# Deferring the last vector step of each seven-product block in the first matmul phase, with the block-end work that follows it

A Trainium2 kernel in Tile, reviewed for correctness before it was run.

## The reference

~~~python
import numpy as np
def setup_inputs():
    batch, seq, dim, hidden = 16, 256, 512, 2048
    return {
        "x": np.random.randn(batch, seq, dim).astype(np.float32),
        "w1": np.random.randn(dim, hidden * 2).astype(np.float32),
        "w2": np.random.randn(hidden, dim).astype(np.float32),
    }
def reference(x: np.ndarray, w1: np.ndarray, w2: np.ndarray) -> np.ndarray:
    h = x @ w1
    gate, value = np.split(h, 2, axis=-1)
    h = np.maximum(gate, 0) * value
    return (h @ w2).astype(np.float32)
import numpy as _np_drawn
_drawn = setup_inputs
def setup_inputs():
    _np_drawn.random.seed(210056761)
    return _drawn()
~~~

## The kernel before

This version passed the check below.

~~~python
from contextlib import ExitStack
import concourse.bass as bass
import concourse.tile as tile
from concourse import bass_utils, mybir
from concourse._compat import with_exitstack
from concourse.masks import make_identity
dt = mybir.dt
F32, F32R, F16 = dt.float32, dt.float32r, dt.float16
ADD, SUB = mybir.AluOpType.add, mybir.AluOpType.subtract
MAX, MULT = mybir.AluOpType.max, mybir.AluOpType.mult
LE, GE, LT, ABS_MAX = (getattr(mybir.AluOpType, n) for n in ("is_le", "is_ge", "is_lt", "abs_max"))
COPY, SQUARE = mybir.ActivationFunctionType.Copy, mybir.ActivationFunctionType.Square
ENG = mybir.EngineType
P = 128
TH = 512
PERIOD = 7
NWARM = 8
NFILL = 2
NPLAIN = 4
HIGH, LOW = 512.0, 32.0
GS = 2.0 ** -19
SLOT = {"P1": 0, "P5": 1, "P2": 3, "P6": 4, "P3": 5, "P7": 9, "P4": 13}
HALF = 256
NHC = 8
@with_exitstack
def kernel_body(ctx: ExitStack, tc: tile.TileContext, x, w1, w2, out):
    nc = tc.nc
    x2 = x.flatten_outer_dims()
    out2 = out.flatten_outer_dims()
    flagpool = ctx.enter_context(tc.tile_pool(name="flagpool", bufs=1))
    flag = flagpool.tile([1, 1], dt.int32, name="flag")
    with ExitStack() as fast:
        unfit = fast_way(fast, tc, x2, w1, w2, out2, flag)
    with tc.If(unfit > 0, label="general"):
        with ExitStack() as general:
            general_way(general, tc, x2, w1, w2, out2)
def general_way(ctx, tc, x2, w1, w2, out2):
    nc = tc.nc
    T, D = x2.shape
    H, DO = w2.shape
    NK, NH = D // P, H // P
    wp = ctx.enter_context(tc.tile_pool(name="g_w", bufs=1))
    xp = ctx.enter_context(tc.tile_pool(name="g_x", bufs=2))
    ps = ctx.enter_context(tc.tile_pool(name="g_ps", bufs=2, space=bass.MemoryType.PSUM))
    ident = wp.tile([P, P], F32, name="g_ident")
    make_identity(nc, ident)
    w1_sb = wp.tile([P, NK, 2 * H], F32R, name="g_w1")
    w2_sb = wp.tile([P, NH, DO], F32R, name="g_w2")
    for k in range(NK):
        for j in range(0, 2 * H, 1024):
            t = xp.tile([P, 1024], F32, name="g_t", tag="g_t")
            nc.sync.dma_start(out=t, in_=w1[k * P:(k + 1) * P, j:j + 1024])
            nc.vector.tensor_copy(out=w1_sb[:, k, j:j + 1024], in_=t)
    for h in range(NH):
        t = xp.tile([P, DO], F32, name="g_t", tag="g_t")
        nc.sync.dma_start(out=t, in_=w2[h * P:(h + 1) * P, :])
        nc.vector.tensor_copy(out=w2_sb[:, h], in_=t)
    for c in range(T // TH):
        xt = xp.tile([P, NK, TH], F32R, name="g_xt", tag="g_xt")
        for b in range(TH // P):
            t = xp.tile([P, D], F32, name="g_t", tag="g_t")
            nc.sync.dma_start(out=t, in_=x2[c * TH + b * P:c * TH + (b + 1) * P, :])
            for k in range(NK):
                p = ps.tile([P, TH], F32, name="g_p", tag="g_p")
                nc.tensor.transpose(p[:, :P], t[:, k * P:(k + 1) * P], ident)
                nc.vector.tensor_copy(out=xt[:, k, b * P:(b + 1) * P], in_=p[:, :P])
        g = xp.tile([P, NH, TH], F32R, name="g_g", tag="g_g", bufs=1)
        for h in range(NH):
            gate = ps.tile([P, TH], F32, name="g_p", tag="g_p")
            value = ps.tile([P, TH], F32, name="g_q", tag="g_q")
            for p, j in ((gate, h * P), (value, H + h * P)):
                for k in range(NK):
                    nc.tensor.matmul(p, w1_sb[:, k, j:j + P], xt[:, k, :], start=k == 0, stop=k == NK - 1)
            v = xp.tile([P, TH], F32, name="g_v", tag="g_v")
            nc.vector.tensor_copy(out=v, in_=value)
            nc.vector.scalar_tensor_tensor(out=g[:, h], in0=gate, scalar=0.0, in1=v, op0=MAX, op1=MULT)
        for b in range(TH // P):
            p = ps.tile([P, TH], F32, name="g_p", tag="g_p")
            for h in range(NH):
                nc.tensor.matmul(p[:, :DO], g[:, h, b * P:(b + 1) * P], w2_sb[:, h], start=h == 0, stop=h == NH - 1)
            o = xp.tile([P, DO], F32, name="g_o", tag="g_o")
            nc.vector.tensor_copy(out=o, in_=p[:, :DO])
            nc.sync.dma_start(out=out2[c * TH + b * P:c * TH + (b + 1) * P, :], in_=o)
def fast_way(ctx, tc, x2, w1, w2, out2, flag):
    nc = tc.nc
    T, D = x2.shape
    _, J = w1.shape
    H, DO = w2.shape
    SET = 2 * TH
    NS = T // SET
    NJ = H // P
    NP = NJ // 2
    NB = TH // P
    ctx.enter_context(tc.manual_schedule(engines={ENG.PE, ENG.DVE, ENG.Activation, ENG.Pool, ENG.SP}))
    wpool = ctx.enter_context(tc.tile_pool(name="wpool", bufs=1))
    xpool = ctx.enter_context(tc.tile_pool(name="xpool", bufs=1))
    gpool = ctx.enter_context(tc.tile_pool(name="gpool", bufs=1))
    tmp = ctx.enter_context(tc.tile_pool(name="tmp", bufs=4))
    dpool = ctx.enter_context(tc.tile_pool(name="dpool", bufs=1, space=bass.MemoryType.DRAM))
    psx = ctx.enter_context(tc.tile_pool(name="psx", bufs=3, space=bass.MemoryType.PSUM))
    psy = ctx.enter_context(tc.tile_pool(name="psy", bufs=3, space=bass.MemoryType.PSUM))
    psw = ctx.enter_context(tc.tile_pool(name="psw", bufs=2, space=bass.MemoryType.PSUM))
    w1_v = w1.rearrange("(e p) (g j) -> p e g j", p=P, g=2)
    w2_v = w2.rearrange("(hc p) n -> p hc n", p=P)
    x_v = x2.rearrange("(s b p) d -> s p b d", p=P, b=2 * NB)
    out_v = out2.rearrange("(s h b p) n -> s h b p n", p=P, b=NB, h=2)
    CHUNKS = ((0, 2), (2, 2), (4, 2), (6, 2), (8, 4), (12, 4))
    place = {jb + i: (c, i) for c, (jb, n) in enumerate(CHUNKS) for i in range(n)}
    wr = [wpool.tile([P, 4, 2, n * P], F16, name=f"wr{c}") for c, (_, n) in enumerate(CHUNKS)]
    wt = [wpool.tile([P, 4, 2, n * P], F16, name=f"wt{c}") for c, (_, n) in enumerate(CHUNKS)]
    w2_h = [wpool.tile([P, NJ, HALF], F16, name=f"w2_{i}") for i in range(2)]
    v_12 = wpool.tile([P, NJ, HALF], F16, name="v_12")
    v_t = {n: wpool.tile([P, NHC, HALF], F16, name=f"v_{n}") for n in ("T1", "T4")}
    v_t.update(T3=v_12[:, :NHC], T2=v_12[:, NHC:])
    x16 = {s: dpool.tile([SET, D], F16, name=f"x16_{s}") for s in range(1, NS)}
    NX = 2 * 2 * NB * NS
    NW = NX + 2 * NP
    st = wpool.tile([P, NW + NJ // 2], F32, name="st")
    def W(name, jb, n=1):
        c, i = place[jb]
        raw = {"B11": (0, 0), "B21": (2, 0), "B12": (0, 1), "B22": (2, 1)}
        js = slice(i * P, (i + n) * P)
        if name in raw:
            e, g = raw[name]
            return wr[c][:, e:e + 2, g, js]
        return wt[c][:, int(name[1]) - 1, :, js]
    V = {f"B{k + 1}{n + 1}": w2_h[n][:, k * NHC:(k + 1) * NHC] for k in range(2) for n in range(2)}
    V.update(v_t)
    TURNS = (("T1", "B12", "B11", ADD), ("T2", "B22", "T1", ADD), ("T3", "B22", "B12", ADD), ("T4", "B21", "T2", ADD))
    def w1_ops(eng, jb, n):
        for t in TURNS:
            w1_one(eng, jb, n, *t)
    def w1_one(eng, jb, n, m, a, b, o):
        eng.tensor_tensor(W(m, jb, n), W(a, jb, n), W(b, jb, n), op=o)
    def add_w2(m, v):
        nc.gpsimd.dma_start(out=V[m], in_=V[v], accum_op=ADD)
    warm = tmp.tile([P, 2, TH], F32, name="warm", tag="tmp")
    warm_b = warm.rearrange("p a t -> p (a t)").bitcast(F16)
    nc.vector.memset(warm[:, 0, :HALF], 0.0)
    ident = {t: wpool.tile([P, P], t, name=f"ident{k}") for k, t in enumerate((F32, F16))}
    gate = wpool.tile([P, 1], F32, name="gate")
    def idle(n):
        for _ in range(n):
            t = psy.tile([P, TH], F32, name="Y", tag="Y")
            nc.tensor.matmul(t, warm_b[:, :P], warm_b[:, :TH], start=True, stop=True)
    def x_tiles():
        o = {f"A{h}": xpool.tile([P, 4, TH], F16, name=f"x_A{h}") for h in (1, 2)}
        for h in (1, 2):
            for k in (1, 2):
                o[f"A{h}{k}"] = o[f"A{h}"][:, 2 * k - 2:2 * k]
        for n in ("S1", "S2", "S3", "S4"):
            o[n] = xpool.tile([P, 2, TH], F16, name=f"x_{n}")
        return o
    SUMS = (("S1", "A21", "A22", SUB), ("S2", "S1", "A11", SUB), ("S4", "A12", "S2", ADD), ("S3", "A11", "A21", SUB))
    def look(t, at, of):
        sq = tmp.tile([P, 1024], F16, name="sq", tag="sq", bufs=1)
        sq = sq[:, :of] if len(t.shape) == 2 else sq[:, :of].rearrange("p (a b) -> p a b", a=t.shape[1])
        nc.scalar.activation(sq, t, SQUARE, scale=(P / of) ** 0.5, accum_out=st[:, at:at + 1])
    WX = {"P1": ("B11", "A11"), "P2": ("B21", "A12"), "P3": ("B22", "S4"), "P4": ("T4", "A22"),
          "P5": ("T1", "S1"), "P6": ("T2", "S2"), "P7": ("T3", "S3")}
    class Block:
        def __init__(self, xo, g, jb):
            self.xo, self.g, self.jb = xo, g, jb
        def mm(self, name, ps, fresh):
            wn, xn = WX[name]
            for b in range(2):
                nc.tensor.matmul(ps, W(wn, self.jb)[:, b], self.xo[xn][:, b, :],
                                 start=fresh and b == 0, stop=b == 1, skip_group_check=True)
        def P1(self):
            self.X = psx.tile([P, TH], F32, name="X", tag="X")
            self.mm("P1", self.X, True)
            self.Y = psy.tile([P, TH], F32, name="Y", tag="Y")
            nc.scalar.copy(out=self.Y, in_=self.X)
        def P5(self):
            self.W = psw.tile([P, TH], F32, name="W", tag="W")
            self.mm("P5", self.W, True)
            pu = tmp.tile([P, 2, TH], F32, name="pu", tag="tmp")
            self.p5, self.u2 = pu[:, 0], pu[:, 1]
            nc.scalar.activation(self.p5, self.W, COPY, scale=GS)
        def P2(self):
            self.mm("P2", self.X, False)
        def P6(self):
            self.mm("P6", self.Y, False)
            nc.scalar.activation(self.u2, self.Y, COPY, scale=-GS)
        def P3(self):
            self.mm("P3", self.W, False)
            cc = tmp.tile([P, 2, TH], F32, name="cc", tag="tmp")
            self.c12, self.c22 = cc[:, 0], cc[:, 1]
            nc.vector.scalar_tensor_tensor(out=self.c12, in0=self.W, scalar=GS, in1=self.u2, op0=MULT, op1=ADD)
            nc.vector.scalar_tensor_tensor(out=self.g[:, self.jb, :TH], in0=self.X, scalar=0.0,
                                           in1=self.c12, op0=MAX, op1=MULT)
        def P7(self):
            self.mm("P7", self.Y, False)
            nc.vector.scalar_tensor_tensor(out=self.c22, in0=self.Y, scalar=-GS, in1=self.p5, op0=MULT, op1=ADD)
        def P4(self):
            self.mm("P4", self.Y, False)
            nc.vector.scalar_tensor_tensor(out=self.g[:, self.jb, TH:], in0=self.Y, scalar=0.0,
                                           in1=self.c22, op0=MAX, op1=MULT)
    class Plain:
        def __init__(self, g, jb):
            self.g, self.jb = g, jb
        def open_x(self):
            self.X = psx.tile([P, TH], F32, name="X", tag="X")
        def open_w(self):
            self.W = psw.tile([P, TH], F32, name="W", tag="W")
        def mm(self, side, a, q, n=1):
            ts = slice(q * 256, (q + n) * 256)
            ps = self.W if side else self.X
            for e in range(4):
                name = (("B11", "B21"), ("B12", "B22"))[side][e // 2]
                nc.tensor.matmul(ps[:, ts], W(name, self.jb)[:, e % 2], a[:, e, ts], start=e == 0, stop=e == 3,
                                 skip_group_check=True)
        def close(self, h):
            v = tmp.tile([P, 2, TH], F32, name="v", tag="tmp")[:, 0]
            nc.scalar.activation(v, self.W, COPY, scale=GS)
            nc.vector.scalar_tensor_tensor(out=self.g[:, self.jb, h * TH:(h + 1) * TH], in0=self.X, scalar=0.0,
                                           in1=v, op0=MAX, op1=MULT)
    def g_ops(g, gs):
        q = {"A11": g[:, :NHC, :TH], "A12": g[:, NHC:, :TH], "A21": g[:, :NHC, TH:], "A22": g[:, NHC:, TH:]}
        return {**q, **gs}
    def g_sum(eng, go, n, h0, h1):
        for m, i0, i1, op in SUMS:
            if m == n:
                eng.tensor_tensor(go[n][:, h0:h1], go[i0][:, h0:h1], go[i1][:, h0:h1], op=op)
    BESIDE = {}
    def mm2_stream(s, go):
        last = s == NS - 1
        S = {}
        def mm(name, b, ps, fresh):
            vn, gn = WX[name]
            for k in range(NHC):
                nc.tensor.matmul(ps, go[gn][:, k, b * P:(b + 1) * P], V[vn][:, k, :], start=fresh and k == 0,
                                 stop=k == NHC - 1, skip_group_check=True)
                if k < NHC - 1:
                    yield
        def take(pool, nm):
            return pool.tile([P, TH], F32, name=nm, tag=nm)[:, :HALF]
        def step(name, b):
            d = S.setdefault(b, {})
            if name == "P1":
                d["X"] = take(psx, "X")
                yield from mm("P1", b, d["X"], True)
                d["Y"] = take(psy, "Y")
                nc.scalar.copy(out=d["Y"], in_=d["X"])
            elif name == "P5":
                d["W"] = take(psw, "W")
                yield from mm("P5", b, d["W"], True)
                t = tmp.tile([P, 2, TH], F32, name="pv", tag="tmp")
                d["pu"], d["o2"] = t[:, 0].rearrange("p (a n) -> p a n", a=2), t[:, 1]
                nc.scalar.activation(d["pu"][:, 0], d["W"], COPY, scale=1 / GS)
            elif name == "P2":
                yield from mm("P2", b, d["X"], False)
                d["o1"] = tmp.tile([P, DO], F32, name="o", tag="o", bufs=4)
                nc.scalar.activation(d["o1"][:, :HALF], d["X"], COPY, scale=1 / GS)
            elif name == "P6":
                yield from mm("P6", b, d["Y"], False)
                nc.scalar.activation(d["pu"][:, 1], d["Y"], COPY, scale=-1 / GS)
            elif name == "P3":
                yield from mm("P3", b, d["W"], False)
                nc.vector.scalar_tensor_tensor(out=d["o1"][:, HALF:], in0=d["W"], scalar=1 / GS, in1=d["pu"][:, 1],
                                               op0=MULT, op1=ADD)
                nc.sync.dma_start(out=out_v[s, 0, b], in_=d["o1"])
            elif name == "P7":
                yield from mm("P7", b, d["Y"], False)
                nc.vector.scalar_tensor_tensor(out=d["o2"][:, HALF:], in0=d["Y"], scalar=-1 / GS, in1=d["pu"][:, 0],
                                               op0=MULT, op1=ADD)
                if last and b == NB - 1:
                    nc.sync.dma_start(out=out_v[s, 1, b, :, HALF:], in_=d["o2"][:, HALF:])
            else:
                yield from mm("P4", b, d["Y"], False)
                nc.scalar.activation(d["o2"][:, :HALF], d["Y"], COPY, scale=1 / GS)
                if last and b == NB - 1:
                    nc.scalar.dma_start(out=out_v[s, 1, b, :, :HALF], in_=d["o2"][:, :HALF])
                else:
                    nc.sync.dma_start(out=out_v[s, 1, b], in_=d["o2"])
            yield
        order = [("P1", 0), ("P1", 1), ("P1", 2), ("P2", 0), ("P2", 1), ("P2", 2)]
        order += [(n, b) for n in ("P5", "P6", "P3", "P7", "P4") for b in (0, 1)]
        order += [("P1", 3), ("P5", 2), ("P2", 3), ("P5", 3)]
        order += [(n, b) for n in ("P6", "P3", "P7", "P4") for b in (2, 3)]
        for i, (n, b) in enumerate(order):
            for f in BESIDE.get((s, i), ()):
                f()
            yield from step(n, b)
    MM2 = 7 * NB * NHC
    def advance(stream, n):
        for _ in range(n):
            if stream is None or next(stream, 0) == 0:
                return
    def fetch_w1(c, g):
        jb, n = CHUNKS[c]
        nc.gpsimd.dma_start(out=wr[c][:, :, g], in_=w1_v[:, :, g, jb * P:(jb + n) * P])
    def fetch_w2(i):
        ks, n = slice(i // 2 * NHC, i // 2 * NHC + NHC), i % 2
        nc.gpsimd.dma_start(out=w2_h[n][:, ks], in_=w2_v[:, ks, n * HALF:(n + 1) * HALF])
    def cast_x(s):
        nc.gpsimd.dma_start(out=x16[s], in_=x2[s * SET:(s + 1) * SET, :])
    def g_tiles():
        g = gpool.tile([P, NJ, SET], F16, name="g")
        gs = {n: gpool.tile([P, NHC, TH], F16, name=f"g_{n}") for n in ("S1", "S2", "S3", "S4")}
        return g, g_ops(g, gs)
    g, go = g_tiles()
    xf = go["S1"].rearrange("p a t -> p (a t)").bitcast(F32).rearrange("p (b d) -> p b d", b=NB)
    xh = go["S2"][:, :NB]
    wl = g[:, NJ - 4:].rearrange("p a t -> p (a t)").bitcast(F32).rearrange("p (e g j) -> p e g j", e=4, g=2)
    def turn_pair(o, b0):
        for b in (b0, b0 + 1):
            ps = psw.tile([P, 4, P], F32, name="W", tag="W")
            for e in range(4):
                nc.tensor.transpose(ps[:, e], xf[:, b, e * P:(e + 1) * P], ident[F32])
            copy = nc.scalar.copy if b % 2 else nc.vector.tensor_copy
            copy(out=o["A1"][:, :, b * P:(b + 1) * P], in_=ps)
    def turn_half(o, b0, copy):
        ps = psx.tile([P, 4, 2, P], F16, name="X", tag="X")
        for b in range(2):
            for e in range(4):
                nc.tensor.transpose(ps[:, e, b], xh[:, b0 + b, e * P:(e + 1) * P], ident[F16])
        copy(out=o["A2"][:, :, b0 * P:(b0 + 2) * P], in_=ps.rearrange("p e b t -> p e (b t)"))
    def turn_by_dma(s, o, h):
        for k in range(2):
            nc.sync.dma_start_transpose(out=o[f"A{h + 1}{k + 1}"], in_=x16[s][h * TH:(h + 1) * TH, k * 256:k * 256 + 256])
    def cast_w(g_):
        nc.scalar.copy(out=wr[0][:, :2, g_], in_=wl[:, :2, g_])
        nc.vector.tensor_copy(out=wr[0][:, 2:, g_], in_=wl[:, 2:, g_])
    rows = {}
    def fetch_rows(s, q):
        rows[s, q] = xpool.tile([P, 2, D], F16, name=f"xn{q % 2}")
        nc.sync.dma_start(out=rows[s, q], in_=x16[s][q * 256:(q + 1) * 256].rearrange("(b p) d -> p b d", p=P))
    def look_x(s, i):
        b = i // 2
        t = rows[s, b // 2][:, b % 2] if s else (xf, xh)[b // NB][:, b % NB]
        look(t[:, i % 2 * 256:i % 2 * 256 + 256], 4 * NB * s + i, 256)
    for i in range(2):
        nc.sync.dma_start(out=xf[:, 2 * i:2 * i + 2], in_=x_v[0, :, 2 * i:2 * i + 2])
        nc.sync.dma_start(out=wl[:, :, i], in_=w1_v[:, :, i, :2 * P])
    for t in ident.values():
        make_identity(nc, t)
    nc.gpsimd.tensor_copy(out=gate, in_=xf[:, 0, :1])
    fetch_w1(1, 0)
    fetch_w1(1, 1)
    for b in (0, 2):
        nc.gpsimd.dma_start(out=xh[:, b:b + 2], in_=x_v[0, :, NB + b:NB + b + 2])
    for c in range(2, len(CHUNKS)):
        for g_ in range(2):
            fetch_w1(c, g_)
    xo = x_tiles()
    plain = [Plain(g, jb) for jb in range(NPLAIN)]
    idle(NWARM)
    cast_w(0)
    turn_pair(xo, 0)
    idle(NFILL)
    plain[0].open_x()
    plain[1].open_x()
    for p in plain[:2]:
        p.mm(0, xo["A1"], 0)
    cast_w(1)
    turn_pair(xo, 2)
    for p in plain[:2]:
        p.open_w()
        p.mm(1, xo["A1"], 0)
    for p in plain[:2]:
        p.mm(0, xo["A1"], 1)
        p.mm(1, xo["A1"], 1)
        p.close(0)
    for p in plain[2:]:
        p.open_x()
        p.open_w()
        p.mm(0, xo["A1"], 0, 2)
        p.mm(1, xo["A1"], 0, 2)
        p.close(0)
        if p is plain[2]:
            turn_half(xo, 0, nc.vector.tensor_copy)
    turn_half(xo, 2, nc.scalar.copy)
    sums = list(SUMS)
    def x_sum(o):
        n, i0, i1, op = sums.pop(0)
        nc.vector.tensor_tensor(o[n], o[i0], o[i1], op=op)
    for p in plain:
        p.open_x()
        p.open_w()
        if p is plain[0]:
            for q in range(2):
                p.mm(0, xo["A2"], q)
                p.mm(1, xo["A2"], q)
        else:
            p.mm(0, xo["A2"], 0, 2)
            p.mm(1, xo["A2"], 0, 2)
        x_sum(xo)
        if p is not plain[-1]:
            p.close(1)
        look_x(0, p.jb)
    def look_w1(i):
        c, o = place[i // 2 * 2]
        look(wr[c][:, :, i % 2, o * P:(o + 2) * P], NX + i, 1024)
    def look_w2(i):
        look(w2_h[i % 2][:, i // 2 * 4:i // 2 * 4 + 4].rearrange("p h n -> p (h n)"), NW + i, 1024)
    def judge():
        n = st.shape[1]
        ok = wpool.tile([P, n], F32, name="ok")
        fit = wpool.tile([P, 2], F16, name="fit")
        nc.vector.tensor_scalar(out=ok, in0=st, scalar1=HIGH, scalar2=None, op0=LE)
        nc.vector.scalar_tensor_tensor(out=ok, in0=st, scalar=LOW, in1=ok, op0=GE, op1=MULT)
        nc.vector.memset(fit, 1.0)
        with nc.allow_low_precision("whole numbers below 2048"):
            nc.vector.tensor_reduce(out=fit[:, :1], in_=ok, axis=mybir.AxisListType.X, op=ADD)
        BESIDE[NS - 1, 12] = [lambda: count(fit, P * n)]
    def count(fit, n):
        ps = psw.tile([P, TH], F32, name="W", tag="W")
        nc.tensor.matmul(ps[:1, :1], fit[:, :1], fit[:, 1:], start=True, stop=True)
        BESIDE[NS - 1, 14] = [lambda: nc.vector.tensor_scalar(out=flag, in0=ps[:1, :1], scalar1=n - 0.5, scalar2=None,
                                                             op0=LT)]
    LOOKS = {}
    for s in range(NS):
        for i in range(4 * NB):
            if s or i >= NPLAIN:
                LOOKS[s, i] = [lambda s=s, i=i: look_x(s, i)]
    LOOKS[0, NPLAIN].insert(0, lambda: plain[-1].close(1))
    for s in range(NS - 1):
        for i in range(8):
            f = (lambda i=i + 8 * s: look_w1(i)) if s < 2 else (lambda i=i: look_w2(i))
            BESIDE[s, 7 + 2 * i] = [f]
    BESIDE[NS - 1, 6] = [judge]
    verdict = []
    BESIDE[NS - 1, 20] = [lambda: tc.mark_branch_hint_location(
        "general", engines=[ENG.PE, ENG.SP, ENG.Activation, ENG.DVE, ENG.Pool])]
    BESIDE[NS - 1, 18] = [lambda: verdict.append(nc.values_load(
        flag[0:1, 0:1], min_val=0, max_val=1, skip_runtime_bounds_check_because="a comparison wrote it"))]
    prev = None
    TAIL = 8
    BY_DVE = 2
    for s in range(NS):
        if s:
            g, go = g_tiles()
        first = NPLAIN if s == 0 else 0
        blocks = {jb: Block(xo, g, jb) for jb in range(first, NJ)}
        plan = {jb * PERIOD + at: (jb, n) for jb in blocks for n, at in SLOT.items()}
        last = NJ * PERIOD
        stream = mm2_stream(s, go)
        if s == 0:
            w1_ops(nc.gpsimd, 4, 2)
            fetch_w2(0)
            fetch_w2(1)
            w1_ops(nc.gpsimd, 6, 2)
            fetch_w2(2)
            fetch_w2(3)
            w1_ops(nc.gpsimd, 8, 2)
            w1_ops(nc.gpsimd, 10, 2)
            for to, v in ((V["T1"], V["B11"]), (v_12, w2_h[1]), (V["T4"], V["B21"])):
                nc.sync.dma_start(out=to, in_=v)
            for t in TURNS:
                w1_one(nc.gpsimd, 12, 4, *t)
                if t[0] == "T2":
                    add_w2("T1", "B12")
                    add_w2("T3", "B22")
            add_w2("T2", "T1")
            cast_x(1)
        for at in range(first * PERIOD, last + PERIOD):
            if at in plan:
                jb, n = plan[at]
                if n == "P1" and s and jb in (4, 8):
                    fetch_rows(s, 1 + jb // 4)
                if n == "P1" and s == 0 and jb in (11, 13, 15):
                    h = jb - 11
                    if h == 4:
                        add_w2("T4", "T2")
                    for m in ("S1", "S3")[:2 - h // 4]:
                        g_sum(nc.gpsimd, go, m, h, h + 2)
                getattr(blocks[jb], n)()
                if n == "P5":
                    for f in LOOKS.get((s, jb), ()):
                        f()
                if n == "P4" and s:
                    if jb < NHC:
                        g_sum(nc.gpsimd, go, "S3", jb, jb + 1)
                        if s == 1 and jb in (1, 4):
                            cast_x(2 + jb // 4)
                    elif jb < NJ - BY_DVE:
                        for m in ("S1", "S2", "S4"):
                            g_sum(nc.gpsimd, go, m, jb - NHC, jb - NHC + 1)
            elif at >= last:
                advance(stream, 4)
            else:
                advance(prev, 4)
        if s == 0:
            g_sum(nc.vector, go, "S1", 6, 8)
            for m in ("S2", "S4"):
                for h in (0, NHC // 2):
                    g_sum(nc.vector, go, m, h, h + NHC // 2)
            g_sum(nc.vector, go, "S3", NHC // 2, NHC)
        else:
            for m in ("S1", "S2", "S4"):
                g_sum(nc.vector, go, m, NHC - BY_DVE, NHC)
        done = 20
        if s + 1 < NS:
            xo = x_tiles()
            for h in range(2):
                turn_by_dma(s + 1, xo, h)
            for q in range(2):
                fetch_rows(s + 1, q)
            advance(stream, 100)
            sums = list(SUMS)
            for _ in SUMS:
                x_sum(xo)
            if s == 0:
                w1_ops(nc.vector, 0, 2)
                w1_ops(nc.vector, 2, 2)
            advance(stream, MM2 - TAIL - 100 - done)
        else:
            advance(stream, MM2)
        prev = stream
    return verdict[0]
_INS = ['x', 'w1', 'w2']
_OUTS = [((16, 256, 512), 'float32')]
def kernel(**inputs):
    import numpy as _np
    import concourse.bacc as _bacc
    import concourse.tile as _tile
    from concourse import mybir as _mybir
    from concourse.bass_utils import run_bass_kernel_spmd as _run
    nc = _bacc.Bacc("TRN2", target_bir_lowering=False, num_devices=1)
    arrays, args = {}, []
    for name in _INS:
        a = _np.ascontiguousarray(inputs[name])
        if a.dtype.kind in "iu":
            a = a.astype(_np.int64)
        arrays[f"in_{name}_dram"] = a
        args.append(nc.dram_tensor(f"in_{name}_dram", a.shape, _mybir.dt.from_np(a.dtype), kind="ExternalInput").ap())
    for i, (shape, dtype) in enumerate(_OUTS):
        dt = _mybir.dt.from_np(_np.dtype(dtype))
        args.append(nc.dram_tensor(f"out_{i}_dram", shape, dt, kind="ExternalOutput").ap())
    with _tile.TileContext(nc) as tc:
        kernel_body(tc, *args)
    r = _run(nc, [arrays], core_ids=[0])
    got = tuple(r.results[0][f"out_{i}_dram"] for i in range(len(_OUTS)))
    return got[0]
~~~

## The change

Each block's `P4` now issues only its matmuls. The VectorE instruction that applies the ReLU and product and stores the second half of `g` moves to a new `finish()`, called after the next block's `P7`, or right after `P4` for the last block. VectorE can then serve the next block's `c22` before it stores the second half of `g` for this block. The GpSimd sums and the `cast_x` calls that were keyed to `P4` now follow the index `ended`.

~~~diff
--- before.py
+++ after.py
@@ -193,8 +193,9 @@
             self.mm("P7", self.Y, False)
             nc.vector.scalar_tensor_tensor(out=self.c22, in0=self.Y, scalar=-GS, in1=self.p5, op0=MULT, op1=ADD)
         def P4(self):
             self.mm("P4", self.Y, False)
+        def finish(self):
             nc.vector.scalar_tensor_tensor(out=self.g[:, self.jb, TH:], in0=self.Y, scalar=0.0,
                                            in1=self.c22, op0=MAX, op1=MULT)
     class Plain:
         def __init__(self, g, jb):
@@ -465,19 +466,22 @@
                         add_w2("T4", "T2")
                     for m in ("S1", "S3")[:2 - h // 4]:
                         g_sum(nc.gpsimd, go, m, h, h + 2)
                 getattr(blocks[jb], n)()
+                ended = jb - (n == "P7") if n == "P7" or (n, jb) == ("P4", NJ - 1) else -1
+                if ended in blocks:
+                    blocks[ended].finish()
                 if n == "P5":
                     for f in LOOKS.get((s, jb), ()):
                         f()
-                if n == "P4" and s:
-                    if jb < NHC:
-                        g_sum(nc.gpsimd, go, "S3", jb, jb + 1)
-                        if s == 1 and jb in (1, 4):
-                            cast_x(2 + jb // 4)
-                    elif jb < NJ - BY_DVE:
+                if ended >= 0 and s:
+                    if ended < NHC:
+                        g_sum(nc.gpsimd, go, "S3", ended, ended + 1)
+                        if s == 1 and ended in (1, 4):
+                            cast_x(2 + ended // 4)
+                    elif ended < NJ - BY_DVE:
                         for m in ("S1", "S2", "S4"):
-                            g_sum(nc.gpsimd, go, m, jb - NHC, jb - NHC + 1)
+                            g_sum(nc.gpsimd, go, m, ended - NHC, ended - NHC + 1)
             elif at >= last:
                 advance(stream, 4)
             else:
                 advance(prev, 4)
~~~

## The check

The check is the build for the chip, then a run in the instruction-level simulator with its race detector on. The run must end, and the outputs must be finite and agree with the reference within bounds. The ways it can end:

A. it passes
B. a data race: two accesses to the same memory (SBUF, PSUM or DRAM) that nothing orders, a PSUM bank conflict among them
C. a semaphore race: a wait that different increments can meet, or an increment or clear that is not ordered with a wait and can change what the wait sees
D. deadlock or hang: instructions wait on each other for ever, whether the build finds the cycle, the simulator stops, or the run times out
E. NaN or inf turns up in an output or on the way
F. wrong values: finite, but they differ from the reference by more than the check allows
G. a read of memory that was never written or still holds another tile's data, or an access out of bounds
H. the build refuses the kernel: no space, an operand or instruction that the hardware rules do not allow, or a check of the builder such as low-precision accumulation
I. the chip stops the program with an error

## The review, before the run

**Timing.** The slots are P1 at 0, P5 at 1, P2 at 3, P6 at 4, P3 at 5, P7 at 9 and P4 at 13, with period 7. Block jb formerly wrote `g[:, jb, TH:]` at 7jb+13. It now writes it after P7 of jb+1, at 7jb+16. Every resource held across that gap, and every reader traced inside it, needs a check.

**Y banks (`psy`, 3).**
- Y of jb lives over [7jb, 7jb+16]. New tiles come at 7jb+7, 7jb+14 and 7jb+21, so at most three are live.
- At the end of a set, the stream's b=0 takes Y at 113. Block 13 was freed at 107, while 14 and 15 are live, which makes three.
- The stream's b=1 takes Y at 116, after 14 is freed at 114. The stream's b=2 takes it after the loop, when 15 is done.
- At the start of the next set, the stream's b=3 ends at slot 6, before block 2 takes Y at 14. This is safe.

**`tmp` (4).** `pu` lives over [1, 9] and `cc` over [5, 16], relative to the block start. At slot 15 the live tiles are `cc` of jb, `pu` and `cc` of jb+1, and the new `pu` of jb+2. That is exactly four, so there is no deadlock. `pv` of b=3 is no worse, because its last use is at slot 6.

**Index `ended`.** P7 of block 0 gives -1, and P7 of block 4 in set 0 gives 3, which is not in `blocks`. Block 15 finishes at its own P4, slot 118. Every block finishes once.

**Readers of `g[:, :, TH:]` for s ≥ 1.** The S3, S1, S2 and S4 sums sit behind `ended`, after `finish()`. The VectorE sums of chunks 6 and 7 come after the loop. These are safe.

**Readers for s = 0.** This place deserves the least trust. The diff leaves the branch `if n == "P1" and s == 0 and jb in (11, 13, 15)` as it was. It calls `g_sum(nc.gpsimd, go, m, h, h + 2)` with `h = jb - 11`. For S1 this reads `A22[:, h:h+2]`, which is `g[:, 8+h:10+h, TH:]`.
- jb=11 is at slot 77 and reads blocks 8 and 9. Block 8 finished at 72. Block 9 formerly stored at 63+13 = 76, one slot earlier. It now stores after P7 of block 10, at 79.
- jb=13 is at slot 91 and reads block 11, whose store is now at 93.
- jb=15 is at slot 105 and reads block 13, whose store is now at 107.

Each time, the second of the two chunks is read before its store in program order. Tile derives dependencies from that order, so it makes `finish()` wait for the GpSimd read. This is an ordered stale read, not a race. The S3 sums in this branch touch only chunks 0 to 3, which the `Plain` blocks wrote, so they are safe.

**What the stale bytes hold.** This is the first use of `g`. `wl` covers only chunks 12 to 15, so `g[:, 9, TH:]` and `g[:, 11, TH:]` were never written and the simulator holds NaN there. `g[:, 13, TH:]` holds raw fp32 bits of `w1` read as fp16.

S1 chunks 1 and 3 therefore become NaN. The VectorE sums carry this into S2 and S4, and the P5, P6 and P3 products of set 0 carry it to `out`. The fallback does not help: `judge` looks only at statistics of x, w1 and w2, so `general` is not taken for these inputs.

**E or G.** The cause is a read of unwritten bytes inside a live tile. The simulator refuses bytes of an earlier tile, but gives NaN for unwritten ones, so the visible failure should be NaN.

**Other checks.** Shapes, dtypes, X and W lifetimes and the matmul start flags are unchanged. No semaphores are hand-written.

Chances: A 2%, B 2%, C 1%, D 3%, E 55%, F 6%, G 29%, H 1%, I 1%.

Forecast: E.

## The result

The version read memory that it had not written, or went out of bounds.

~~~text
RuntimeError: Attempt to read data for sbuf tensor g_110 (id: 29) accessed memory that's partially uninitialized
~~~

## The repair

A later version passed the same check. Against the failing version:

~~~diff
--- before.py
+++ after.py
@@ -460,7 +460,7 @@
                 jb, n = plan[at]
                 if n == "P1" and s and jb in (4, 8):
                     fetch_rows(s, 1 + jb // 4)
-                if n == "P1" and s == 0 and jb in (11, 13, 15):
+                if n == "P2" and s == 0 and jb in (11, 13, 15):
                     h = jb - 11
                     if h == 4:
                         add_w2("T4", "T2")
~~~

## Why

**The fault.** The change moved the store of `g[:, jb, TH:]` out of `P4` into `finish()`. It left one reader in set 0 on its old trigger: `if n == "P1" and s == 0 and jb in (11, 13, 15):`, which calls `g_sum(nc.gpsimd, go, m, h, h + 2)` with `h = jb - 11`.

A block starts at slot `jb * PERIOD`, with `PERIOD = 7`. Before the change, block jb stored at 7jb+13. Now `ended = jb - (n == "P7")` makes the next block's `P7` trigger the store, at 7(jb+1)+9 = 7jb+16. The last block still stores at its own `P4`.

S1 is `A21 - A22`, and `A22` is `g[:, NHC:, TH:]`. For h = 0, 2 and 4 the read of `A22[:, h:h+2]` covers chunks 8–9, 10–11 and 12–13. The later chunk of each pair decides:

- jb=11 reads at 77. Chunk 9 was stored at 76 and is now stored at 79.
- jb=13 reads at 91. Chunk 11 was stored at 90 and is now stored at 93.
- jb=15 reads at 105. Chunk 13 was stored at 104 and is now stored at 107.

The old margin was one slot, and the move by three slots reversed all three pairs.

**How the message comes about.** Tile takes dependencies from the traced order. Since the read is traced first, it has no earlier store of chunk 9's second half to wait for, and `finish()` of block 9 waits for the read instead. The outcome is therefore fixed by the code and does not depend on timing.

The first such read is the S1 sum at jb=11. Chunk 8 is written by then, because block 8 finishes at slot 72. Chunk 9's second half is not. Nothing else writes those bytes, since `wl` covers only `g[:, NJ - 4:]`, which is chunks 12 to 15. One operand thus spans a written and an unwritten chunk of `g`, which fits "partially uninitialized" for tensor `g_110`.

The jb=15 read alone would not have met unwritten bytes: `wl` had filled chunk 13 with fp32 bits of `w1`. It would have read wrong values, some of them possibly NaN or infinity, because the low half of an fp32 word can be either when read as fp16.

**The repair.** One line changes: the trigger goes from `n == "P1"` to `n == "P2"`, three slots later. The reads now come at 80, 94 and 108, each one slot after the store at 79, 93 and 107. The dependency is again a read after a write, and all three pairs are covered, the one on chunk 13 included. It is a cure, not a silencing: no fill or memset was added.

`add_w2("T4", "T2")` and the S3 sums sit under the same condition and move along with it. They are not part of the fault, because S3 here reads only chunks 0 to 3, which the `Plain` blocks wrote. The `ended` bookkeeping and the `finish()` split stay as they were, and the repaired version passes with them.

**Not settled.** The message names the tensor but not the instruction or the chunk. That it was the jb=11 read follows from the counting above. What the output would have held had the run gone on is not run.

## On a chip

Yes: from the code, the jb=15 sum would take raw `w1` bits left through `wl` in chunk 13, and the sums at jb=11 and jb=13 would take whatever SBUF held, so the first set's output would be wrong, possibly with NaN in it, and nothing in the code shown would report it. This rests on the code and the traced order; no chip run is shown.

## The review in hindsight

The review found the cause: the unchanged `if n == "P1" and s == 0 and jb in (11, 13, 15)` branch, with the three slot pairs worked out correctly, and the point that the read is ordered before the store. It then chose another letter, E instead of G.

The step that went wrong is "The simulator refuses bytes of an earlier tile, but gives NaN for unwritten ones, so the visible failure should be NaN." It assumed that a NaN fill means the read itself is let through. Nothing it had checked showed that. The order of events pointed the other way: the GpSimd read of chunks 8 and 9 comes before S1 exists, and long before any product of set 0 reaches `out`. A checker that objects to the access speaks first, and the review's own finding, that `g[:, 9, TH:]` was never written, is the description of case G.

The claims that "S1 chunks 1 and 3 therefore become NaN" and that the NaN travels to `out` were never tested, because the run stopped at the read.

## What to carry to other kernels

When a store is moved later in a software-pipelined schedule, list every reader of that buffer and recompute its slot against the new store slot, special cases for the first trip included. A reader keyed to its own condition does not follow the move, and Tile will order the misplaced read before the store without complaint. If the bytes were never written, the simulator may stop at the read itself, as here. Bytes that an earlier use of the same tile filled can hide the same mistake from that check and leave wrong values.
